# A change to a kernel

A Trainium2 kernel in Tile. Each change is traced through the code before it is run; then its result is given, and at the end why.

## The inputs

From the reference program:

~~~python
D_MODEL = 1024
BATCH = 1
SEQ = 256
DEPTH = 2
A_HEADS = 4
A_KEY_DIM = 128
A_VAL_DIM = 128
A_KEY_WIDTH = A_HEADS * A_KEY_DIM
A_WIDTH = A_HEADS * A_VAL_DIM
HGRN_CHUNK = 64
B_WIDTH = D_MODEL - A_WIDTH
B_BLOCKS = 8
B_BLOCK_DIM = B_WIDTH // B_BLOCKS
B_CONV = 4
RG_C = 8.0
C_HEADS = 16
C_HEAD_DIM = D_MODEL // C_HEADS
Q_BLOCK = 128
D_FF = 2816
FFN_CONV = 3
EPS = 1e-6
N_EVEN = (DEPTH + 1) // 2
N_ODD = DEPTH // 2
EVEN_SIZES = (A_KEY_WIDTH, A_KEY_WIDTH, A_WIDTH, A_WIDTH, B_WIDTH, B_WIDTH)
EVEN_IN = sum(EVEN_SIZES)
ODD_SIZES = (D_MODEL, D_MODEL, D_MODEL, C_HEADS)
ODD_IN = sum(ODD_SIZES)
CTX_LEN = 256
GRID_W = 64
NORM_EPS = 1e-6
HY_WIDTH = 1024
HY_SHORT = 3
HY_EMB = 33
HY_BANDS = (HY_EMB - 1) // 2
HY_HIDDEN = 64
HY_TARGET = 1e-2
HY_SHORT_DECAY_PCT = 0.3
HY_LONG_DECAY_PCT = 1.5
ATT_HEADS = 8
ATT_KV_HEADS = 2
HEAD_DIM = 128
ATT_WIDTH = ATT_HEADS * HEAD_DIM
ROPE_THETA = 10000.0
EVEN_MIX = HY_WIDTH + ATT_WIDTH
EVEN_IN_2 = sum(EVEN_SPLITS)
ML_V = 256
def setup_inputs(seed=0):
    out = dict(first_inputs(seed))
    for name, value in second_inputs(seed + 1).items():
        if name != "x":
            out[name + "_2"] = value
    return out
def setup_inputs(seed=0):
    import zlib
    import numpy as np
    out = dict(_drawn_inputs(seed))
    spreads = {}
    factors = {'hgrn_lb_logits': 8.0,
     'rg_ba': 8.0,
     'rg_bx': 8.0,
     'ffn_conv_b': 4.518,
     'b_mod_2': 2.692,
     'g_pre_2': 5.813,
     'g_post_2': 7.382,
     'e_conv_b_2': 8.0,
     'e_filt_freq_2': 8.0,
     'e_q_norm_2': 8.0,
     'e_k_norm_2': 8.0,
     'o_conv_b_2': 200.0,
     'o_head_norm_2': 139.481}
    for name, (base, spread) in spreads.items():
        noise = np.random.default_rng([zlib.crc32(name.encode()), seed]).standard_normal(out[name].shape)
        drawn = base * np.exp(spread * noise) if base else spread * noise
        out[name] = jnp.asarray(drawn.astype(out[name].dtype))
    for name, factor in factors.items():
        out[name] = (out[name] * factor).astype(out[name].dtype)
    return out
~~~

## The kernel

This version passes the check below. Parts that the changes do not touch are left out, as marked.

~~~python
from contextlib import ExitStack
import numpy as np
import concourse.bass as bass
import concourse.tile as tile
from concourse import mybir
F32 = mybir.dt.float32
F32R = mybir.dt.float32r
BF16 = mybir.dt.bfloat16
U32 = mybir.dt.uint32
ACT = mybir.ActivationFunctionType
ALU = mybir.AluOpType
AX = mybir.AxisListType
PSUM = bass.MemoryType.PSUM
P = 128
T = 256
D = 1024
EPS = 1e-6
VCOLS = [
# ... lines 19 to 21 left out
    ("gpre", 16), ("gpost", 16), ("cond", 16), ("bmod", 48), ("ecw", 72), ("ecb", 24),
    ("fb1", 1), ("ffr", 1), ("fb2", 1), ("hyb", 8), ("qn", 1), ("kn", 1),
    ("ocw", 48), ("ocb", 16), ("gateb", 1),
]
VOFF, _n = {}, 0
for _k, _c in VCOLS:
# ... lines 28 to 33 stand in the diff
    V, S, G, PE = nc.vector, nc.scalar, nc.gpsimd, nc.tensor
    cst = es.enter_context(tc.tile_pool(name="cst", bufs=1))
    class _Small:
        pools = {n: es.enter_context(tc.tile_pool(name=f"sm{n}", bufs=b)) for n, b in (("x", 6), ("c", 4))}
        cur = "x"
        def tile(self, *a, **k):
            return self.pools[self.cur].tile(*a, **k)
    sm = _Small()
    wx = es.enter_context(tc.tile_pool(name="wx", bufs=3))
    hx = es.enter_context(tc.tile_pool(name="hx", bufs=1))
    pp = es.enter_context(tc.tile_pool(name="pp", bufs=2, space=PSUM))
    def tt(o, a, b, op, eng=None):
        (eng or V).tensor_tensor(out=o, in0=a, in1=b, op=op)
    def tsc(o, a, s1, s2=None, op0=ALU.mult, op1=None, eng=None):
        if s2 is None:
            (eng or V).tensor_scalar(out=o, in0=a, scalar1=s1, scalar2=None, op0=op0)
        else:
            (eng or V).tensor_scalar(out=o, in0=a, scalar1=s1, scalar2=s2, op0=op0, op1=op1)
    def stt(o, a, s, b, op0, op1, **kw):
        V.scalar_tensor_tensor(out=o, in0=a, scalar=s, in1=b, op0=op0, op1=op1, **kw)
    def act(o, a, f, **kw):
# ... lines 55 to 60 stand in the diff
        PE.matmul(o, lhsT=l, rhs=r, start=start, stop=stop)
    def r3(o, ks):
        n = len(ks)
        for i, ((lh, ll), (rh, rl)) in enumerate(ks):
            mm(o, lh, rh, i == 0, False)
            mm(o, lh, rl, False, False)
# ... lines 67 to 74 left out
    ident = cst.tile([P, P], F32, name="ident")
# ... lines 76 to 82 left out
    def vc(name, i, n=1):
        o = VOFF[name] + i
        return vt[:, o:o + n]
    class Weights:
# ... lines 87 to 92 stand in the diff
            raw = p.tile([P, 1024], F32, name=f"{g}raw", tag=f"{g}raw", bufs=self.nraw)
            self.eng.dma_start(out=raw, in_=self.src[i])
            hi = p.tile([P, 1024], F32R, name=f"{g}hi", tag=f"{g}hi")
            lo = p.tile([P, 1024], F32R, name=f"{g}lo", tag=f"{g}lo")
            act(hi, raw, ACT.Copy)
            tt(lo, raw, f32(hi), ALU.subtract)
            return hi, lo
    def rstd(ss, n, mul):
        ms = sm.tile([P, 16], F32, name="ms")[:, 0:n]
        rs = sm.tile([P, 16], F32, name="rs")[:, 0:n]
        tsc(ms, ss, mul, EPS, ALU.mult, ALU.add)
        G.tensor_tensor(out=rs, in0=ms, in1=nhalf[:, 0:n], op=ALU.pow)
        return rs
# ... lines 106 to 112 stand in the diff
            n = xs[t] if inplace else pool.tile([P, D], F32, name=f"{tagx}xn", tag=f"{tagx}xn", bufs=2)
            tsc(n, xs[t], rs)
            xn.append(n)
        xh = hp.tile([P, 8, T], F32R, name=f"{htag}h", tag=f"{htag}h")
        xl = hp.tile([P, 8, T], F32R, name=f"{htag}l", tag=f"{htag}l")
        for j in range(4):
            pt = pp.tile([P, 2, T], F32, name="pt", tag=ps, bufs=4 if ps == "acc" else 2)
            for kk in range(2):
                for t in range(2):
# ... lines 122 to 128 stand in the diff
                    tsc(tmp[:, kk, :], pt[:, kk, :], scale(k), bias(k), ALU.mult, ALU.add)
                tt(xl[:, 2 * j:2 * j + 2, :], tmp, f32(xh[:, 2 * j:2 * j + 2, :]), ALU.subtract)
                continue
            for kk in range(2):
                k = 2 * j + kk
                sc = scale(k)
# ... lines 135 to 140 left out
    def projB(W, h, n=2, ps="mm"):
        p = pp.tile([P, 2, T], F32, name="pj", tag=ps, bufs=2)
        for m in range(n):
            hi, lo = W.next()
            r3(p[:, m, :], [((hi[:, k * P:(k + 1) * P], lo[:, k * P:(k + 1) * P]),
                             (h[0][:, k, :], h[1][:, k, :])) for k in range(8)])
        return p
    def projA(W, h, ps="mm"):
        p = pp.tile([P, 2, T], F32, name="pj", tag=ps, bufs=2)
        ws = [W.next(), W.next()]
        for t in range(2):
            r3(p[:, t, :], [((h[0][:, k, t * P:(t + 1) * P], h[1][:, k, t * P:(t + 1) * P]),
                             tuple(w[:, (k % 4) * T:(k % 4 + 1) * T] for w in ws[k // 4])) for k in range(8)])
# ... lines 154 to 183 stand in the diff
    def layer(fill_row, scale, bias, body):
        with tc.tile_pool(name="row", bufs=1, reuse_waits="tile") as pr:
            row = pr.tile([P, D], F32, name="grow")
            fill_row(row)
            h = norm_x(scale, bias)
            acc = body(h)
            with tc.tile_pool(name="pst", bufs=1, reuse_waits="tile") as pq:
# ... lines 191 to 196 left out
    def layer_hgrn(h):
        with tc.tile_pool(name="p1", bufs=1, reuse_waits="tile") as p1:
            W = Weights(A["w_e0"], wx, "x", 4, nc.sync)
# ... lines 200 to 203 left out
            mx, e = lb[:, 0], lb[:, 1:4]
# ... lines 205 to 311 left out
            mh = hx.tile([P, 8, T], F32R, name="hh", tag="hh")
# ... lines 313 to 340 left out
            for t in range(2):
# ... lines 342 to 348 left out
                sq = t4("sq", (P, 4, P), 1, "sq")
                act(sq, p, ACT.Square)
                ss = sm.tile([P, 4], F32, name="ss4")
                V.tensor_reduce(out=ss, in_=sq, axis=AX.X, op=ALU.add)
                rs = rstd(ss, 4, 1.0 / P)
# ... lines 354 to 356 left out
            for j in range(2):
                p = pp.tile([P, 2, T], F32, name="oTp", tag="acc", bufs=4)
                for m in range(2):
                    for t in range(2):
                        PE.transpose(p[:, m, t * P:(t + 1) * P], on[:, t, 2 * j + m, :], ident)
                for m in range(2):
                    i = 2 * j + m
                    act(mh[:, i, :], p[:, m, :], ACT.Identity, scale=hn2[:, i:i + 1])
                    stt(ml[:, i, :], p[:, m, :], hn2[:, i:i + 1], f32(mh[:, i, :]), ALU.mult, ALU.subtract)
# ... lines 366 to 373 stand in the diff
            Wu = Weights(A[f"w_up{l}"], wx, "x", 4, nc.sync)
            Wd = Weights(A[f"w_dn{l}"], wx, "x", 4, nc.sync)
            acc = []
            def half_(j, g):
                p = projB(Wu, h)
                c = pf.tile([P, 2, T], F32, name="hc", tag=f"hc{g}")
                for m in range(2):
                    i = 22 * g + 2 * j + m
                    act(c[:, m, :], p[:, m, :], ACT.Identity, scale=vc(f"fcw{l}", 88 + i), bias=vc(f"fcb{l}", i))
# ... lines 383 to 394 stand in the diff
                b = half_(j, 1)
                tt(a, a, b, ALU.mult)
# ... lines 397 to 406 stand in the diff
            dmask = p3.tile([P, P], BF16, name="dmask", bufs=1)
            G.dma_start(out=dmask, in_=A["cmin"])
            identb = p3.tile([P, P], BF16, name="identb", bufs=1)
            V.tensor_copy(identb, ident)
# ... lines 411 to 414 left out
            W = Weights(A["w_o1f"], wx, "x", 4, nc.sync)
            hi, lo = W.next()
            p = pp.tile([P, 2, T], F32, name="pj", tag="mm", bufs=2)
# ... lines 418 to 437 left out
            W = Weights(A["w_o1"], wx, "x", 4, nc.sync)
# ... lines 439 to 442 left out
            mh = p3.tile([P, 8, T], F32R, name="mh", bufs=1)
            ml = p3.tile([P, 8, T], F32R, name="ml", bufs=1)
            for j in range(8):
                p = projB(W, h)
                kT = p3.tile([P, T], F32, name="kT")
                qT = p3.tile([P, T], F32, name="qT")
                act(kT, p[:, 0, :], ACT.Copy)
                act(qT, p[:, 1, :], ACT.Copy, scale=0.125)
                po = pp.tile([P, 2, T], F32, name="po", tag="acc", bufs=4)
                for hh in range(2):
                    hd, r0 = 2 * j + hh, 64 * hh
                    rr = slice(r0, r0 + 64)
                    pl = pp.tile([P, 4, P], F32, name="pl", tag="acc", bufs=4)
# ... lines 456 to 462 left out
                    mx = sm.tile([P, 3], F32, name="mx")
# ... lines 464 to 467 left out
                    ex = p3.tile([P, 3, P], F32, name="ex")
                    sx = sm.tile([P, 2], F32, name="sx")
# ... lines 470 to 474 left out
                    pt = pp.tile([P, 4, P], F32, name="ptp", tag="acc", bufs=4)
                    for i in range(3):
                        PE.transpose(pt[:, i, :], ex[:, i, :], ident)
                    eT = p3.tile([P, 3, P], F32, name="eT")
                    act(eT, pt[:, 0:3, :], ACT.Copy)
                    vs = slice(hd * 64, hd * 64 + 64)
                    mm(po[rr, 0, :], v[:, 0, vs], flat(eT[:, 0:2, :]), True, False)
                    mm(po[rr, 0, P:T], v[:, 1, vs], eT[:, 2, :], False, True)
                act(mh[:, j, :], po[:, 0, :], ACT.Copy)
# ... lines 484 to 491 stand in the diff
        for n in range(6):
            p = pp.tile([P, 512], F32, name="mdp", tag="cx", bufs=2)
            i = 0
            for kp in range(4):
                hi, lo = W.next()
# ... lines 497 to 515 left out
    def gate_row(o, l, s, ps, halves=(0, 1)):
# ... lines 517 to 521 left out
    def hyena_filter():
        with tc.tile_pool(name="fp", reuse_waits="tile", bufs=1, side="right") as fp:
# ... lines 524 to 542 left out
            for b in range(4):
# ... lines 544 to 568 left out
                for nm, op in (("s", ALU.add), ("d", ALU.subtract)):
                    f_ = fp.tile([P, 2, T], F32, name="fsd")
                    tt(f_, hs[1], hs[0], op)
                    r_ = [fp.tile([P, 2, T], F32R, name=f"f{nm}{q}") for q in "hl"]
# ... lines 573 to 579 left out
    def dft(src, ty, ps="cx"):
        p = pp.tile([P, 2, T], F32, name="dfp", tag=ps, bufs=2)
        for kt in range(2):
            o = ty * T + kt * P
            r3(p[:, kt, :], [((dff[0][:, t, o:o + P], dff[1][:, t, o:o + P]), (src[0][:, t, :], src[1][:, t, :]))
                             for t in range(2)])
        return p
    class Stream:
        pass
    def conv3(st_, o, p, m, i, wname, bname, nt):
# ... lines 590 to 616 stand in the diff
                tt(b[:, t, :].rearrange("p (g w d) -> p g w d", w=2, d=32), sw,
                   s[:, t, :].rearrange("p (g w d) -> p g w d", w=2, d=32), ALU.mult)
# ... lines 619 to 625 stand in the diff
            if gain is None:
# ... lines 627 to 735 stand in the diff
            o, a, b = o[:, ::-1], a[:, ::-1], b[:, ::-1]
        V.tensor_tensor_scan(out=o, data0=a, data1=b, initial=init, op0=ALU.mult, op1=op1)
    def gates(W, h, pool, pj, tag):
        hi, lo = W.next()
        p = pp.tile([P, 2, T], F32, name="gtp", tag=pj, bufs=2)
# ... lines 741 to 749 left out
        act(u, u, ACT.Tanh, scale=0.5)
        act(u, u, ACT.Ln, scale=0.5, bias=half[0:64])
# ... lines 752 to 758 left out
    def ctx_states(h, W, pool, pj):
        B, u = gates(Weights(A["w_g"], cw, "c", 3, nc.sync), h, pool, pj, "cg")
        mx = pool.tile([64, 1], F32, name="cmx")
        V.tensor_reduce(out=mx, in_=u, axis=AX.X, op=ALU.max)
# ... lines 763 to 769 left out
        act(u, u, ACT.Exp, bias=nmx)
# ... lines 771 to 774 left out
        act(ac, p, ACT.Copy, scale=P ** -0.5)
        for hd in range(8):
# ... lines 777 to 792 left out
            pc = pp.tile([P, 2, T], F32, name="cC", tag=pj, bufs=2)
# ... lines 794 to 797 left out
            act(co, pc, ACT.Copy)
            nc.sync.dma_start(out=Cst[hd], in_=co)
            pn = pp.tile([P, 4], F32, name="cN", tag=pj, bufs=2)
            for d in range(2):
                for t in range(2):
# ... lines 803 to 839 stand in the diff
            nc.sync.dma_start(out=cap, in_=A["cap"])
            sel = l1.tile([P, 64], F32R, name="sel2")
            self_ = l1.tile([P, 64], F32, name="self2")
            nc.sync.dma_start(out=self_, in_=A["sel2"])
            V.tensor_copy(sel, self_)
            B, u = gates(Weights(A["w_g"], wx, "x", 4, nc.sync), h, l1, "mm", "lg")
# ... lines 846 to 854 left out
            for t in range(2):
                p = pp.tile([P, 3, 64], F32, name="clp", tag="cx", bufs=2)
                for i, src in enumerate((M, e[:, 0], e[:, 1])):
                    PE.transpose(p[:, i, :], src[:, t * P:(t + 1) * P], ident[0:64, 0:64])
                act(cl[:, t], p, ACT.Copy)
            us = l1.tile([P, T], F32R, name="us")
            act(us[0:64], u, ACT.Copy)
            tt(us[64:128], u, f32(us[0:64]), ALU.subtract)
# ... lines 863 to 869 stand in the diff
                for m in range(2):
                    conv3(None, qk[:, m, :], p, m, 8 * m + hd, "ocw", "ocb", 16)
                act(th, qk, ACT.Tanh, scale=0.5)
                stt(qk, th, 1.0, qk, ALU.add, ALU.mult)
                tsc(qk, qk, 0.5)
# ... lines 875 to 879 left out
                so = w2("so")
                act(so, p, ACT.Tanh, scale=0.5)
                p = projA(W, h)
                zg = w2("zg")
                act(zg, p, ACT.Tanh, scale=0.5)
                stt(zg, zg, 1.0, p, ALU.add, ALU.mult)
# ... lines 886 to 896 stand in the diff
                rsum = sm.tile([P, 2, 2], F32, name="rsum")
                for d in range(2):
                    c = 32 * d + hd
                    for t in range(2):
                        n = P if t == d else T
                        s0 = P if (d == 1 and t == 1) else 0
                        s1 = s0 + n
                        m0 = P if (d == 0 and t == 0) else 0
                        w = wt[d][:, t, s0:s1]
# ... lines 906 to 915 stand in the diff
                cs_ = lambda i: cl[:, :, i, :].rearrange("p t (d r) -> p t d r", d=2)[:, :, :, hd]
                den = sm.tile([P, 2, 2], F32, name="den")
                wi = sm.tile([P, 2, 2], F32, name="wi")
                tt(den, pn, cs_(2), ALU.mult)
# ... lines 920 to 923 left out
                V.reciprocal(out=den, in_=den)
                tt(wi, den, cs_(2), ALU.mult)
                for t in range(2):
                    a, b = wt[1 - t][:, t, :], wt[t][:, t, t * P:(t + 1) * P]
# ... lines 928 to 940 stand in the diff
                hh = w2("hh")
                ss = sm.tile([P, 2], F32, name="ss2")
                for t in range(2):
                    act(hh[:, t, :], pc[t][:, 0, :], ACT.Identity, scale=wi[:, t, 0:1])
                    stt(hh[:, t, :], pc[t][:, 1, :], wi[:, t, 1:2], hh[:, t, :], ALU.mult, ALU.add)
                tt(hh, pv, hh, ALU.add)
                stt(hh, so, 1.0, hh, ALU.add, ALU.mult)
                for t in range(2):
                    act(so[:, t, :], hh[:, t, :], ACT.Square, accum_out=ss[:, t:t + 1])
# ... lines 950 to 967 stand in the diff
    tc.cur_priority += 50000
    layer(from_dram(A["post"][1]), lambda k: vc("g1", k), None, lambda h: layer_ffn(0, h))
    p_x = tc.cur_priority
    tc.cur_priority = p_ctx
    sm.cur = "c"
    cper = es.enter_context(tc.tile_pool(name="cper", bufs=1, side="right"))
    ces = ExitStack()
    cw = ces.enter_context(tc.tile_pool(name="cw", reuse_waits="tile", bufs=2, side="right"))
    drp = es.enter_context(tc.tile_pool(name="drp", bufs=1, space=bass.MemoryType.DRAM))
    Hd = [drp.tile([P, 2, 2, T], F32, name=f"Hd{b}") for b in range(4)]
# ... lines 978 to 983 left out
    kv_ctx = (cper.tile([P, 2, T], F32, name="kTc"), cper.tile([P, 2, T], F32, name="vc"))
# ... lines 985 to 991 left out
    act(cs, c2, ACT.Tanh, scale=0.5)
# ... lines 993 to 999 left out
    for dst, nm in ((dff, "dff"), (dfi, "dfi")):
        raw = cw.tile([P, 1024], F32, name="craw", tag="craw", bufs=3)
        nc.sync.dma_start(out=raw, in_=A[nm])
        act(flat(dst[0]), raw, ACT.Copy)
        tt(flat(dst[1]), raw, f32(flat(dst[0])), ALU.subtract)
# ... lines 1005 to 1011 stand in the diff
            r = []
            for t in range(2):
                a = c4(f"xc{t}")
                nc.sync.dma_start(out=a, in_=A["ctx"][t * P:(t + 1) * P, :])
                r.append(a)
# ... lines 1017 to 1021 left out
        W = Weights(A["e_w"], cw, "c", 3, nc.sync)
        Wo = Weights(A["e_woc"], cw, "c", 3, nc.sync)
        y = [c4(f"y{t}") for t in range(2)]
        cur = []
        def mix(i, src):
            if i % 2 == 0:
                cur.clear()
                cur.extend([c0.tile([P, 4, T], F32R, name="cmh", bufs=1), c0.tile([P, 4, T], F32R, name="cml", bufs=1)])
            o = 2 * (i % 2)
            split((cur[0][:, o:o + 2, :], cur[1][:, o:o + 2, :]), src)
            if i % 2 == 1:
                for cb in range(4):
                    hi, lo = Wo.next()
                    p = pp.tile([P, 2, T], F32, name="cop", tag="cx", bufs=2)
                    for t in range(2):
                        r3(p[:, t, :], [((cur[0][:, k, t * P:(t + 1) * P], cur[1][:, k, t * P:(t + 1) * P]),
                                         (hi[:, k * T:(k + 1) * T], lo[:, k * T:(k + 1) * T])) for k in range(4)])
                    for t in range(2):
                        ys = y[t][:, cb * T:(cb + 1) * T]
                        if i == 1:
# ... lines 1042 to 1064 stand in the diff
        for t in range(2):
            if dbg and "xc" in dbg:
                nc.sync.dma_start(out=dbg["xc"][t * P:(t + 1) * P, :], in_=y[t])
        hctx = ctx_norm(y, 1)
    tc.cur_priority = p_x
    sm.cur = "x"
    layer(from_dram(A["post"][2]), lambda k: vc("g2", k), None, layer_fox)
    with tc.tile_pool(name="c1", reuse_waits="tile", bufs=1, side="right") as c1:
# ... lines 1073 to 1088 left out
def pack(I):
    o = {}
    vt = np.zeros((P, NV), np.float32)
    def col(name, vec, at=0):
# ... lines 1093 to 1115 left out
    q, f, v, g, xb, yb = (w[:, i * 512:(i + 1) * 512] for i in range(6))
# ... lines 1117 to 1133 left out
    J = {k[:-2]: v for k, v in I.items() if k.endswith("_2")}
# ... lines 1135 to 1155 left out
    tl = np.linspace(0.0, 1.0, T, dtype=f32)[:, None]
# ... lines 1157 to 1164 left out
    x0, x1, xv, gh = (_colmajor(w[:, i * D:(i + 1) * D]).reshape(4, 2, P, D) for i in range(4))
    q = _tokmajor(w[:, 4 * D:5 * D]).reshape(4, 2, P, D)
    kk, vv = _tokmajor(w[:, 5120:5376]), _tokmajor(w[:, 5376:5632])
    ga = _colmajor(w[:, 5632:]).reshape(4, 2, P, D)
    o["e_w"] = np.concatenate([kk, vv, np.concatenate([x1, xv, x0, gh], 1).reshape(32, P, D),
# ... lines 1170 to 1176 stand in the diff
    for half_, pv in enumerate((pos // 64, pos % 64)):
        a_ = pv.astype(f32)[:, None] * inv_f
        for w_ in range(2):
            sl = slice(64 * half_ + 32 * w_, 64 * half_ + 32 * w_ + 32)
            cos[:, sl] = np.cos(a_)
            sin[:, sl] = np.sin(a_) * (1 if w_ else -1)
    o["rope"] = np.stack([np.tile(c_, (1, 2)).reshape(2, P, T).transpose(1, 0, 2) for c_ in (cos, sin)])
    def partner(g_):
        return g_.reshape(2, 2, 32)[:, ::-1].reshape(P)
    o["qkg"] = np.stack([np.tile(z_, 2) for n_ in ("e_q_norm", "e_k_norm") for z_ in (J[n_][0], partner(J[n_][0]))])
# ... lines 1187 to 1207 left out
def kernel(**inputs):
# ... lines 1209 to 1212 left out
    arrays, A = {}, {}
    for name, a in pack({k: np.asarray(v) for k, v in inputs.items()}).items():
        arrays[f"in_{name}_dram"] = a
        A[name] = nc.dram_tensor(f"in_{name}_dram", a.shape, mybir.dt.from_np(a.dtype), kind="ExternalInput").ap()
# ... lines 1217 to 1221 left out
~~~

## The check

Each version is built for the chip and then run in the instruction-level simulator with its race detector on. The run must end, and the outputs must be finite and agree with the reference within bounds. A version can fail by a data race, a semaphore race, a deadlock, NaN or inf, wrong values, a read of memory that it has not written, or a refusal by the build. The simulator fills memory that was never written with NaN and refuses most reads of bytes that still belong to an earlier tile. Tile gives a tile its slot at its first write; tiles of one tag take their slots in the order in which the code first writes them, while other ready work may be reordered; a deadlock over slots is found when the kernel is built.

## Change 1, to the kernel above

~~~diff
--- before.py
+++ after.py
@@ -28,6 +28,7 @@
     VOFF[_k] = _n
     _n += _c
 NV = _n
+RINGS = {"acc": 4, "mm": 2, "cx": 2}
 def emit(tc, A, out, stop=99, dbg=None):
     nc = tc.nc
     es = ExitStack()
@@ -55,6 +56,8 @@
         S.activation(out=o, in_=a, func=f, **kw)
     def f32(a):
         return a.bitcast(F32)
+    def bank(ring, name, shape=(P, 2, T)):
+        return pp.tile(list(shape), F32, name=name, tag=ring, bufs=RINGS[ring])
     def flat(a):
         return a.rearrange("p a b -> p (a b)")
     def mm(o, l, r, start, stop):
@@ -87,6 +90,9 @@
         def __init__(self, src, pool, tag, nraw, eng):
             self.src, self.pool, self.tag, self.nraw, self.eng = src, pool, tag, nraw, eng
             self.i = 0
+        def at(self, i):
+            self.i = i
+            return self
         def next(self):
             i, p, g = self.i, self.pool, self.tag
             self.i += 1
@@ -106,7 +112,7 @@
     def norm_T(xs, pool, hp, tagx, scale, bias=None, ps="acc", htag="h", inplace=False):
         xn = []
         for t in range(2):
-            junk = pool.tile([P, D], BF16, name="junk", tag="w2")
+            junk = pool.tile([P, D], BF16, name="junk", tag="ya")
             ss = sm.tile([P, 1], F32, name="ss")
             act(junk, xs[t], ACT.Square, accum_out=ss)
             rs = rstd(ss, 1, 1.0 / D)
@@ -122,7 +128,7 @@
                     k = 2 * j + kk
                     PE.transpose(pt[:, kk, t * P:(t + 1) * P], xn[t][:, k * P:(k + 1) * P], ident)
             if bias is not None:
-                tmp = pool.tile([P, 2, T], F32, name="tmp", tag="w2")
+                tmp = pool.tile([P, 2, T], F32, name="tmp", tag="yb")
                 for kk in range(2):
                     k = 2 * j + kk
                     act(xh[:, k, :], pt[:, kk, :], ACT.Identity, scale=scale(k), bias=bias(k))
@@ -154,30 +160,35 @@
         return p
     def acc_new():
         return [[pp.tile([P, 512], F32, name=f"acc{t}{c}", tag="acc", bufs=4) for c in range(2)] for t in range(2)]
-    def down(acc, W, lh, ll, first, last):
-        hi, lo = W.next()
-        for t in range(2):
-            a, b = lh[:, t * P:(t + 1) * P], ll[:, t * P:(t + 1) * P]
-            for c in range(2):
-                wh, wl = hi[:, c * 512:(c + 1) * 512], lo[:, c * 512:(c + 1) * 512]
-                o = acc[t][c]
-                mm(o, a, wh, first, False)
-                mm(o, a, wl, False, False)
-                mm(o, b, wh, False, last)
+    def downs(acc, W, tiles, first, last):
+        n = len(tiles)
+        groups = [[i] for i in range(n)]
+        if last and n > 2:
+            groups = groups[:-3] + [[n - 3, n - 2, n - 1]]
+        for g in groups:
+            ws = [W.next() for _ in g]
+            for t in range(2):
+                for i, (hi, lo) in zip(g, ws):
+                    a, b = (z[:, t * P:(t + 1) * P] for z in tiles[i])
+                    for c in range(2):
+                        wh, wl = hi[:, c * 512:(c + 1) * 512], lo[:, c * 512:(c + 1) * 512]
+                        o = acc[t][c]
+                        mm(o, a, wh, first and i == 0, False)
+                        mm(o, a, wl, False, False)
+                        mm(o, b, wh, False, last and i == n - 1)
     def post_norm(acc, pool, grow, xs):
         for t in range(2):
             ss2 = sm.tile([P, 2], F32, name="ss2")
+            y = pool.tile([P, D], F32, name="pny", tag="pny", bufs=2)
             for c in range(2):
-                junk = pool.tile([P, D], BF16, name="xjunk", tag="xjunk", bufs=1)
-                act(junk[:, 0:512], acc[t][c], ACT.Square, accum_out=ss2[:, c:c + 1])
+                sl = slice(c * 512, (c + 1) * 512)
+                junk = pool.tile([P, 512], BF16, name="xjunk", tag="xjunk", bufs=1)
+                act(junk, acc[t][c], ACT.Square, accum_out=ss2[:, c:c + 1])
+                tt(y[:, sl], acc[t][c], grow[:, sl], ALU.mult)
             ss = sm.tile([P, 1], F32, name="ss")
             tt(ss, ss2[:, 0:1], ss2[:, 1:2], ALU.add)
             rs = rstd(ss, 1, 1.0 / D)
-            for c in range(2):
-                y = pool.tile([P, 512], F32, name="pny", tag="pny", bufs=2)
-                sl = slice(c * 512, (c + 1) * 512)
-                stt(y, acc[t][c], rs, grow[:, sl], ALU.mult, ALU.mult)
-                tt(xs[t][:, sl], xs[t][:, sl], y, ALU.add)
+            stt(xs[t], y, rs, xs[t], ALU.mult, ALU.add)
     def norm_x(scale, bias=None):
         with tc.tile_pool(name="nrm", bufs=2, reuse_waits="tile") as pn:
             return norm_T(x, pn, hx, "x", scale, bias)
@@ -366,8 +377,7 @@
             dump("oaT", f32(mh))
             W = Weights(A["w_eo0"], wx, "x", 4, nc.sync)
             acc = acc_new()
-            for i, k in enumerate((4, 5, 6, 7, 0, 1, 2, 3)):
-                down(acc, W, mh[:, k, :], ml[:, k, :], i == 0, i == 7)
+            downs(acc, W, [(mh[:, k, :], ml[:, k, :]) for k in (4, 5, 6, 7, 0, 1, 2, 3)], True, True)
             return acc
     def layer_ffn(l, h):
         with tc.tile_pool(name="pf", bufs=2, reuse_waits="tile") as pf:
@@ -383,12 +393,12 @@
                     for s in (1, 2):
                         stt(c[:, m, s:], p[:, m, :T - s], vc(f"fcw{l}", (2 - s) * 44 + i), c[:, m, s:], ALU.mult, ALU.add)
                 return c
-            def downs(j, gh, gl):
+            def back(js):
                 if not acc:
                     acc.extend(acc_new())
-                for m in range(2):
-                    down(acc, Wd, gh[:, m, :], gl[:, m, :], j == 0 and m == 0, j == 10 and m == 1)
-            prev = None
+                downs(acc, Wd, [(g_[:, m, :], l_[:, m, :]) for _, g_, l_ in js for m in range(2)],
+                      js[0][0] == 0, js[-1][0] == 10)
+            todo = []
             for j in range(11):
                 a = half_(j, 0)
                 act(a, a, ACT.Gelu_apprx_tanh)
@@ -397,10 +407,11 @@
                 gh = pf.tile([P, 2, T], F32R, name="gh")
                 gl = pf.tile([P, 2, T], F32R, name="gl")
                 split((gh, gl), a)
-                if prev:
-                    downs(*prev)
-                prev = (j, gh, gl)
-            downs(*prev)
+                if todo and j < 10:
+                    back(todo)
+                    todo = []
+                todo.append((j, gh, gl))
+            back(todo)
             return acc
     def layer_fox(h):
         with tc.tile_pool(name="p3", bufs=2, reuse_waits="tile") as p3:
@@ -484,8 +495,7 @@
                 tt(ml[:, j, :], po[:, 0, :], f32(mh[:, j, :]), ALU.subtract)
             W = Weights(A["w_oo1"], wx, "x", 4, nc.sync)
             acc = acc_new()
-            for k in range(8):
-                down(acc, W, mh[:, k, :], ml[:, k, :], k == 0, k == 7)
+            downs(acc, W, [(mh[:, k, :], ml[:, k, :]) for k in range(8)], True, True)
             return acc
     def adaln(l):
         W = Weights(A[f"w_mod{l}"], cw, "c", 3, nc.sync)
@@ -590,27 +600,22 @@
         act(o, p[:, m, :], ACT.Identity, scale=vc(wname, nt + i), bias=vc(bname, i))
         stt(o[:, 1:], p[:, m, :T - 1], vc(wname, i), o[:, 1:], ALU.mult, ALU.add)
         stt(o[:, :T - 1], p[:, m, 1:], vc(wname, 2 * nt + i), o[:, :T - 1], ALU.mult, ALU.add)
-    def gated(pool, p, name):
-        g = pool.tile([P, 2, T], F32, name=name, tag="w2")
-        act(g, p, ACT.Tanh, scale=0.5)
-        stt(g, g, 1.0, p, ALU.add, ALU.mult)
-        return g
-    def even_mixer(lat, h, W, pool, pj, pt, mix, rope=None):
-        def w2(name, dt=F32, **kw):
-            return pool.tile([P, 2, T], dt, name=name, tag="w2", **kw)
-        kT, vv = (kv_lat if lat else kv_ctx)
-        p = projA(W, h, pj)
-        sq = w2("sq")
-        act(sq, p, ACT.Square)
-        ss = sm.tile([P, 4], F32, name="ss4")
-        V.tensor_reduce(out=ss, in_=sq.rearrange("p t (h d) -> p (t h) d", h=2), axis=AX.X, op=ALU.add)
-        rs = rstd(ss, 4, 1.0 / P)
-        kn = w2("kn")
-        tt(kn.rearrange("p t (h d) -> p (t h) d", h=2), p.rearrange("p t (h d) -> p (t h) d", h=2),
-           rs[:, :, None].to_broadcast([P, 4, P]), ALU.mult)
+    def even_mixer(lat, h, W, tl, rings, mix, rope=None):
+        pj, pt, pa = rings
+        def gated(p, name):
+            g = tl(name)
+            act(g, p, ACT.Tanh, scale=0.5)
+            stt(g, g, 1.0, p, ALU.add, ALU.mult)
+            return g
+        def head_rstd(p):
+            sq = tl("sq")
+            act(sq, p, ACT.Square)
+            ss = sm.tile([P, 4], F32, name="ss4")
+            V.tensor_reduce(out=ss, in_=sq.rearrange("p t (h d) -> p (t h) d", h=2), axis=AX.X, op=ALU.add)
+            return rstd(ss, 4, 1.0 / P)
         def rotate(src, tabs):
             c, s = tabs
-            a, b = w2("ra"), w2("rb")
+            a, b = tl("ra"), tl("rb")
             tt(a, src, c, ALU.mult)
             for t in range(2):
                 sw = src[:, t, :].rearrange("p (g w d) -> p g w d", w=2, d=32)[:, :, ::-1, :]
@@ -619,7 +624,7 @@
             tt(a, a, b, ALU.add)
             return a
         def heads_T(o, src, gain):
-            p = pp.tile([P, 2, T], F32, name="hTp", tag=pt, bufs=2)
+            p = bank(pt, "hTp")
             for hh in range(2):
                 for t in range(2):
                     PE.transpose(p[:, hh, t * P:(t + 1) * P], src[:, t, hh * P:(hh + 1) * P], ident)
@@ -627,109 +632,129 @@
                 act(o, p, ACT.Copy)
             else:
                 act(o, p, ACT.Identity, scale=gain)
-        if lat:
-            kn = rotate(kn, rope[1])
-        heads_T(kT, kn, None if lat else vc("kn", 0))
-        p = projA(W, h, pj)
-        act(vv, p, ACT.Copy)
-        def hyena(b):
+        def KV():
+            kT, vv = (kv_lat if lat else kv_ctx)
+            p = projA(W.at(0), h, pj)
+            rs = head_rstd(p)
+            kn = tl("q")
+            tt(kn.rearrange("p t (h d) -> p (t h) d", h=2), p.rearrange("p t (h d) -> p (t h) d", h=2),
+               rs[:, :, None].to_broadcast([P, 4, P]), ALU.mult)
+            if lat:
+                kn = rotate(kn, rope[1])
+            heads_T(kT, kn, None if lat else vc("kn", 0))
+            p = projA(W, h, pj)
+            act(vv, p, ACT.Copy)
+        hy = [{} for _ in range(4)]
+        def conv(name, b, i):
             p = projB(W, h, 2, pj)
-            x1 = w2("x1")
+            o = tl(name)
             for m in range(2):
-                conv3(None, x1[:, m, :], p, m, 8 + 2 * b + m, "ecw", "ecb", 24)
+                conv3(None, o[:, m, :], p, m, 8 * i + 2 * b + m, "ecw", "ecb", 24)
+            return o
+        def S1(b):
+            W.at(4 + 8 * b)
+            x1 = conv("x1", b, 1)
+            g = hy[b]["g"] = conv("g", b, 2)
+            tt(g, g, x1, ALU.mult)
+        def S2(b):
+            W.at(8 + 8 * b)
+            x0 = hy[b]["x0"] = conv("x0", b, 0)
             p = projB(W, h, 2, pj)
-            g = w2("g")
+            s_ = gated(p, "sg")
+            stt(x0, s_, 0.5, x0, ALU.mult, ALU.mult)
+        def S3(b):
+            g = hy[b]["g"]
+            Hb = tl("Hb")
+            nc.sync.dma_start(out=Hb, in_=Hd[b])
+            p = bank(pt, "gTp")
             for m in range(2):
-                conv3(None, g[:, m, :], p, m, 16 + 2 * b + m, "ecw", "ecb", 24)
-            tt(g, g, x1, ALU.mult)
-            p = pp.tile([P, 2, T], F32, name="gTp", tag=pt, bufs=2)
-            for m in range(2):
                 for t in range(2):
                     PE.transpose(p[:, t, m * P:(m + 1) * P], g[:, m, t * P:(t + 1) * P], ident)
-            gT = (w2("gTh", F32R), w2("gTl", F32R))
+            gT = (tl("Yh", F32R), tl("Yl", F32R))
             act(gT[0], p, ACT.Copy)
             tt(gT[1], p, f32(gT[0]), ALU.subtract)
-            p = projB(W, h, 2, pj)
-            x0 = w2("x0")
-            for m in range(2):
-                conv3(None, x0[:, m, :], p, m, 2 * b + m, "ecw", "ecb", 24)
-            p = projB(W, h, 2, pj)
-            s_ = gated(pool, p, "sgh")
-            stt(x0, s_, 0.5, x0, ALU.mult, ALU.mult)
-            Hb = pool.tile([P, 2, 2, T], F32, name="Hb", tag="Hb", bufs=1)
-            nc.sync.dma_start(out=Hb, in_=Hd[b])
-            Y = []
+            Y = hy[b]["Y"] = []
             gc = dft(gT, 0, pt)
             gs = dft(gT, 1, pt)
             for i in range(2):
-                a, b_ = w2("ya"), w2("yb")
+                a, b_ = tl("ya"), tl("yb")
                 tt(a, gc, Hb[:, i], ALU.mult)
                 tt(b_, gs, Hb[:, 1 - i], ALU.mult)
                 tt(a, a, b_, ALU.add if i == 0 else ALU.subtract)
-                r_ = (w2("Yh", F32R), w2("Yl", F32R))
+                r_ = (tl("Yh", F32R), tl("Yl", F32R))
                 split(r_, a)
                 Y.append(r_)
-            p = pp.tile([P, 2, T], F32, name="yip", tag=pt, bufs=2)
+        def S4(b):
+            g, x0, Y = (hy[b][n] for n in ("g", "x0", "Y"))
+            p = bank(pt, "yip")
             for m in range(2):
                 ms = slice(m * P, (m + 1) * P)
                 r3(p[:, m, :], [((Y[ty][0][:, kt, ms], Y[ty][1][:, kt, ms]),
                                  (dfi[0][:, 2 * ty + kt, :], dfi[1][:, 2 * ty + kt, :]))
                                 for ty in range(2) for kt in range(2)])
-            u = w2("u")
+            u = tl("ya")
             for m in range(2):
                 i = 2 * b + m
                 act(u[:, m, :], p[:, m, :], ACT.Identity, scale=finv[:, i:i + 1])
                 stt(u[:, m, :], g[:, m, :], vc("hyb", i), u[:, m, :], ALU.mult, ALU.add)
             tt(u, u, x0, ALU.mult)
             mix(b, u)
-        def attention(j):
-            p = projA(W, h, pj)
-            sq = w2("sq")
-            act(sq, p, ACT.Square)
-            ss = sm.tile([P, 4], F32, name="ss4")
-            V.tensor_reduce(out=ss, in_=sq.rearrange("p t (h d) -> p (t h) d", h=2), axis=AX.X, op=ALU.add)
-            rs = rstd(ss, 4, 1.0 / P)
-            rq = sm.tile([P, 4], F32, name="rq")
+        at = [{} for _ in range(4)]
+        def A1(j):
+            p = projA(W.at(36 + 4 * j), h, pj)
+            rs = head_rstd(p)
+            rq = at[j]["rq"] = sm.tile([P, 4], F32, name="rq")
             tsc(rq, rs, P ** -0.5)
             if lat:
                 q = rotate(p, rope[0])
             else:
-                q = w2("q")
+                q = tl("q")
                 act(q, p, ACT.Copy)
-            qT = w2("qT")
+            qT = at[j]["qT"] = tl("qT")
             heads_T(qT, q, None if lat else vc("qn", 0))
             p = projB(W, h, 2, pj)
-            ga = gated(pool, p, "sga")
+            at[j]["ga"] = gated(p, "ga")
+        def A2(j, ring=None):
+            r = ring or pa
+            rq, qT, ga = (at[j][n] for n in ("rq", "qT", "ga"))
             kvh = j // 2
             keys = [(kv_lat, 0), (kv_lat, 1), (kv_ctx, 0), (kv_ctx, 1)] if lat else [(kv_ctx, 0), (kv_ctx, 1)]
             nk = len(keys)
-            po = pp.tile([P, 2, T], F32, name="pov", tag="acc" if lat else pj, bufs=4 if lat else 2)
+            groups = [[0], [1]] if lat else [[0, 1]]
+            eTs = []
             for hh in range(2):
-                eT = pool.tile([P, nk, T], F32, name="eT", tag="eT", bufs=2 if lat else 1)
-                for t in range(2):
-                    pl = pp.tile([P, 4, P], F32, name="plg", tag="acc" if lat else pj, bufs=4 if lat else 2)
-                    for i in range(nk // 2):
-                        mm(flat(pl[:, 2 * i:2 * i + 2, :]), qT[:, hh, t * P:(t + 1) * P], keys[2 * i][0][0][:, kvh, :], True, True)
-                    mx = sm.tile([P, 1], F32, name="amx")
-                    nb = sm.tile([P, 1], F32, name="anb")
-                    V.tensor_reduce(out=mx, in_=flat(pl[:, 0:nk, :]), axis=AX.X, op=ALU.max)
-                    rc = rq[:, 2 * t + hh:2 * t + hh + 1]
-                    stt(nb, mx, -1.0, rc, ALU.mult, ALU.mult)
-                    ex = pool.tile([P, nk, P], F32, name="ex", tag="ex", bufs=2)
-                    sx = sm.tile([P, 1], F32, name="asx")
-                    act(flat(ex), flat(pl[:, 0:nk, :]), ACT.Exp, scale=rc, bias=nb, accum_out=sx)
+                eT = tl("eT")
+                eTs.append(eT)
+                for ts in groups:
+                    n = len(ts)
+                    pl = bank(r, "plg", (P, n, nk * P))
+                    for x_, t in enumerate(ts):
+                        for i in range(nk // 2):
+                            mm(pl[:, x_, i * T:(i + 1) * T], qT[:, hh, t * P:(t + 1) * P], keys[2 * i][0][0][:, kvh, :], True, True)
+                    mx = sm.tile([P, 2], F32, name="amx")[:, 0:n]
+                    sx = sm.tile([P, 2], F32, name="asx")[:, 0:n]
+                    V.tensor_reduce(out=mx, in_=pl, axis=AX.X, op=ALU.max, negate=True)
+                    ex = tl("ex")
+                    for x_, t in enumerate(ts):
+                        rc = rq[:, 2 * t + hh:2 * t + hh + 1]
+                        tt(mx[:, x_:x_ + 1], mx[:, x_:x_ + 1], rc, ALU.mult)
+                        act(ex[:, x_, :], pl[:, x_, :], ACT.Exp, scale=rc, bias=mx[:, x_:x_ + 1], accum_out=sx[:, x_:x_ + 1])
                     V.reciprocal(out=sx, in_=sx)
-                    tsc(flat(ex), flat(ex), sx)
-                    pe = pp.tile([P, 4, P], F32, name="ptt", tag="acc" if lat else pj, bufs=4 if lat else 2)
-                    for i in range(nk):
-                        PE.transpose(pe[:, i, :], ex[:, i, :], ident)
-                    act(eT[:, :, t * P:(t + 1) * P], pe[:, 0:nk, :], ACT.Copy)
+                    for x_ in range(n):
+                        tsc(ex[:, x_, :], ex[:, x_, :], sx[:, x_:x_ + 1])
+                    pe = bank(r, "ptt", (P, nk, n * P))
+                    for x_ in range(n):
+                        for i in range(nk):
+                            PE.transpose(pe[:, i, x_ * P:(x_ + 1) * P], ex[:, x_, i * P:(i + 1) * P], ident)
+                    act(eT[:, :, ts[0] * P:(ts[-1] + 1) * P], pe, ACT.Copy)
+            po = bank(r, "pov")
+            for hh in range(2):
                 for i, (kv, kt) in enumerate(keys):
-                    mm(po[:, hh, :], kv[1][:, kt, kvh * P:(kvh + 1) * P], eT[:, i, :], i == 0, i == nk - 1)
-            u = w2("uo")
+                    mm(po[:, hh, :], kv[1][:, kt, kvh * P:(kvh + 1) * P], eTs[hh][:, i, :], i == 0, i == nk - 1)
+            u = tl("uo")
             stt(u, ga, 0.5, po, ALU.mult, ALU.mult)
             mix(4 + j, u)
-        return hyena, attention
+        return KV, S1, S2, S3, S4, A1, A2
     kv_lat = []
     def scan(o, a, b, init, op1, rev=False):
         if rev:
@@ -803,37 +828,55 @@
                     mm(pn[:, d:d + 1], ak[:, d, t, :], ones1, t == 0, t == 1)
             act(Nst[:, hd], pn[:, 0:2], ACT.Copy)
     def lat_even(h):
-        with tc.tile_pool(name="l0", bufs=10, reuse_waits="tile") as l0:
-            kv_lat.extend((l0.tile([P, 2, T], F32, name="kTl", bufs=1), l0.tile([P, 2, T], F32, name="vl", bufs=1)))
+        with tc.tile_pool(name="l0", bufs=1, reuse_waits="tile") as l0:
+            bufs = {"x1": 2, "g": 3, "x0": 2, "sg": 1, "Yh": 2, "Yl": 2, "ya": 2, "yb": 2, "q": 1, "ra": 1,
+                    "rb": 1, "qT": 2, "ga": 2, "uo": 1, "Hb": 1, "eT": 2, "ex": 2}
+            def tl(name, dt=F32):
+                shape = {"Hb": [P, 2, 2, T], "eT": [P, 4, T], "ex": [P, 1, 512]}.get(name, [P, 2, T])
+                tag = {"sq": "sg"}.get(name, name)
+                return l0.tile(shape, dt, name=name, tag=tag, bufs=bufs[tag])
+            kv_lat.extend((l0.tile([P, 2, T], F32, name="kTl"), l0.tile([P, 2, T], F32, name="vl")))
             tabs = []
-            gr = l0.tile([P, 4, T], F32, name="gain", bufs=1)
-            nc.sync.dma_start(out=gr, in_=A["qkg"].partition_broadcast(P))
+            gr = tl("Hb")
+            nc.sync.dma_start(out=gr.rearrange("p a b t -> p (a b) t"), in_=A["qkg"].partition_broadcast(P))
             for i in range(2):
                 r_ = []
                 for q in range(2):
-                    t_ = l0.tile([P, 2, T], F32, name=f"rope{i}{q}", bufs=1)
+                    t_ = l0.tile([P, 2, T], F32, name=f"rope{i}{q}")
                     nc.sync.dma_start(out=t_, in_=A["rope"][q])
-                    tt(t_, t_, gr[:, None, 2 * i + q, :].to_broadcast([P, 2, T]), ALU.mult)
+                    tt(t_, t_, gr[:, i, q:q + 1, :].to_broadcast([P, 2, T]), ALU.mult)
                     r_.append(t_)
                 tabs.append(r_)
-            mh = l0.tile([P, 16, T], F32R, name="mh", bufs=1)
-            ml = l0.tile([P, 16, T], F32R, name="ml", bufs=1)
+            mh = l0.tile([P, 16, T], F32R, name="mh")
+            ml = l0.tile([P, 16, T], F32R, name="ml")
             def mix(i, src):
                 split((mh[:, 2 * i:2 * i + 2, :], ml[:, 2 * i:2 * i + 2, :]), src)
-            hy, at = even_mixer(True, h, Weights(A["e_w"], wx, "x", 4, nc.sync), l0, "mm", "cx", mix, tabs)
-            for b in range(4):
-                hy(b)
-            for j in range(4):
-                at(j)
+            KV, S1, S2, S3, S4, A1, A2 = even_mixer(True, h, Weights(A["e_w"], wx, "x", 4, nc.sync), tl,
+                                                    ("mm", "cx", "acc"), mix, tabs)
+            KV()
+            S1(0)
+            A1(0)
+            S2(0)
+            for i in range(1, 4):
+                S1(i)
+                S3(i - 1)
+                A1(i)
+                A2(i - 1)
+                S2(i)
+                S4(i - 1)
             Wo = Weights(A["e_wo"], wx, "x", 4, nc.sync)
+            S3(3)
             acc = acc_new()
-            for k in range(16):
-                down(acc, Wo, mh[:, k, :], ml[:, k, :], k == 0, k == 15)
+            ks = [0, 1, 2, 3, 4, 5, 8, 9, 10, 11, 12, 13, 6, 7, 14, 15]
+            tiles = [(mh[:, k, :], ml[:, k, :]) for k in ks]
+            A2(3, "mm")
+            S4(3)
+            downs(acc, Wo, tiles, True, True)
             return acc
     def lat_odd(h):
         with tc.tile_pool(name="l1", bufs=1, reuse_waits="tile") as l1:
-            def w2(name, shape=(P, 2, T), dt=F32):
-                return l1.tile(list(shape), dt, name=name, tag="w2", bufs=12)
+            def w2(name):
+                return l1.tile([P, 2, T], F32, name=name, tag=name, bufs=1 if name in ("th", "aT", "hh") else 2)
             hn = l1.tile([P, 2048], F32, name="hn")
             nc.sync.dma_start(out=hn, in_=A["hn"].partition_broadcast(P))
             cap = l1.tile([P, 2, T], F32, name="cap")
@@ -863,7 +906,7 @@
             mh = l1.tile([P, 16, T], F32R, name="mh")
             ml = l1.tile([P, 16, T], F32R, name="ml")
             W = Weights(A["o_wl"], wx, "x", 4, nc.sync)
-            def head(hd):
+            def proj(hd):
                 p = projB(W, h)
                 qk = w2("qk")
                 th = w2("th")
@@ -886,11 +929,13 @@
                 stt(zg, zg, 0.25, hn[:, None, hd * T:(hd + 1) * T].to_broadcast([P, 2, T]), ALU.mult, ALU.mult)
                 Cs = l1.tile([P, 2, T], F32, name="Cs", tag="Cs", bufs=2)
                 nc.sync.dma_start(out=Cs, in_=Cst[hd])
-                pu = pp.tile([P, 2, T], F32, name="pu", tag="cx", bufs=2)
+                return q, k, v, so, zg, Cs
+            def mixer(hd, ring, q, k, v, so, zg, Cs):
+                pu = bank("cx", "pu")
                 for d in range(2):
                     c = 32 * d + hd
                     mm(pu[:, d, :], sel[:, c:c + 1].to_broadcast([P, P]), us, True, True)
-                ps_ = pp.tile([P, 2, T], F32, name="ps", tag="cx", bufs=2)
+                ps_ = bank("cx", "ps")
                 for t in range(2):
                     mm(ps_[:, t, :], q[:, t * P:(t + 1) * P], k, True, True)
                 wt = [w2("wt0"), w2("wt1")]
@@ -906,10 +951,10 @@
                         stt(w, pu[:, d, s0:s1], cl[:, t, 0, c:c + 1], cap[:, d, m0:m0 + n], ALU.subtract, ALU.min)
                         act(w, w, ACT.Exp)
                         stt(w, ps_[:, t, s0:s1], P ** -0.5, w, ALU.mult, ALU.mult, accum_out=rsum[:, t, d:d + 1])
-                pn = pp.tile([P, 2, 2], F32, name="pn", tag="mm", bufs=2)
+                pn = bank("cx", "pn", (P, 2, 2))
                 pc = []
                 for t in range(2):
-                    pc_ = pp.tile([P, 2, T], F32, name="pc", tag="acc", bufs=4)
+                    pc_ = bank(ring, "pc")
                     mm(flat(pc_), q[:, t * P:(t + 1) * P], flat(Cs), True, True)
                     mm(pn[:, t, :], q[:, t * P:(t + 1) * P], Nst[:, hd], True, True)
                     pc.append(pc_)
@@ -928,13 +973,13 @@
                     tsc(a, a, den[:, t, 1 - t:2 - t])
                     a = a[:, t * P:(t + 1) * P]
                     stt(a, b, den[:, t, t:t + 1], a, ALU.mult, ALU.add)
-                pa = pp.tile([P, 2, T], F32, name="pa", tag="acc", bufs=4)
+                pa = bank(ring, "pa")
                 for t in range(2):
                     for s_ in range(2):
                         PE.transpose(pa[:, s_, t * P:(t + 1) * P], wt[1 - t][:, t, s_ * P:(s_ + 1) * P], ident)
                 aT = w2("aT")
                 act(aT, pa, ACT.Copy)
-                pv = pp.tile([P, 2, T], F32, name="pv", tag="acc", bufs=4)
+                pv = bank(ring, "pv")
                 for t in range(2):
                     for s_ in range(2):
                         mm(pv[:, t, :], aT[:, s_, t * P:(t + 1) * P], v[:, s_, :], s_ == 0, s_ == 1)
@@ -950,18 +995,21 @@
                 rs = rstd(ss, 2, 0.25 / T)
                 for t in range(2):
                     stt(hh[:, t, :], hh[:, t, :], rs[:, t:t + 1], zg[:, t, :], ALU.mult, ALU.mult)
-                po = pp.tile([P, 2, T], F32, name="pho", tag="acc", bufs=4)
+                po = bank(ring, "pho")
                 for f in range(2):
                     for t in range(2):
                         PE.transpose(po[:, f, t * P:(t + 1) * P], hh[:, t, f * P:(f + 1) * P], ident)
                 act(mh[:, 2 * hd:2 * hd + 2, :], po, ACT.Copy)
                 tt(ml[:, 2 * hd:2 * hd + 2, :], po, f32(mh[:, 2 * hd:2 * hd + 2, :]), ALU.subtract)
+            prev = proj(0)
             for hd in range(8):
-                head(hd)
-            Wo = Weights(A["o_wo"], wx, "x", 4, nc.sync)
-            acc = acc_new()
-            for k in range(16):
-                down(acc, Wo, mh[:, k, :], ml[:, k, :], k == 0, k == 15)
+                cur = proj(hd + 1) if hd < 7 else None
+                if hd == 7:
+                    Wo = Weights(A["o_wo"], wx, "x", 4, nc.sync)
+                    acc = acc_new()
+                mixer(hd, "acc" if hd < 7 else "mm", *prev)
+                prev = cur
+            downs(acc, Wo, [(mh[:, k, :], ml[:, k, :]) for k in range(16)], True, True)
             return acc
     layer(from_dram(A["post"][0]), lambda k: vc("g0", k), None, layer_hgrn)
     p_ctx = tc.cur_priority
@@ -1005,7 +1053,7 @@
     hyena_filter()
     adaln(1)
     hc = ces.enter_context(tc.tile_pool(name="hc", reuse_waits="tile", bufs=1, side="right"))
-    with tc.tile_pool(name="c0", reuse_waits="tile", bufs=10, side="right") as c0:
+    with tc.tile_pool(name="c0", reuse_waits="tile", bufs=1, side="right") as c0:
         def c4(name):
             return c0.tile([P, D], F32, name=name, tag="c4", bufs=2)
         def load_ctx():
@@ -1042,23 +1090,43 @@
                             act(ys, p[:, t, :], ACT.Copy)
                         else:
                             tt(ys, p[:, t, :], ys, ALU.add)
-        hy, at = even_mixer(False, h, W, c0, "cx", "cx", mix)
-        for b in range(4):
-            hy(b)
-        for j in range(4):
-            at(j)
+        tags = {"x1": ("x1", 1), "sg": ("x1", 1), "sq": ("x1", 1), "uo": ("x1", 1), "g": ("g", 2), "qT": ("g", 2),
+                "x0": ("x0", 2), "ga": ("x0", 2), "ya": ("ya", 1), "yb": ("yb", 1), "q": ("yb", 1),
+                "Yh": ("Yh", 2), "Yl": ("Yl", 2), "eT": ("Yh", 2), "ex": ("Yl", 2), "Hb": ("Hb", 1)}
+        def tl(name, dt=F32):
+            tag, n = tags[name]
+            return c0.tile([P, 2, 2, T] if name == "Hb" else [P, 2, T], dt, name=name, tag=tag, bufs=n)
+        KV, S1, S2, S3, S4, A1, A2 = even_mixer(False, h, W, tl, ("cx", "cx", "cx"), mix)
+        KV()
+        S1(0)
+        S2(0)
+        for b in range(1, 4):
+            S1(b)
+            S3(b - 1)
+            S2(b)
+            S4(b - 1)
+        A1(0)
+        S3(3)
+        S4(3)
+        A1(1)
+        A2(0)
+        A1(2)
+        A2(1)
+        A1(3)
+        A2(2)
+        A2(3)
         rs = []
         for t in range(2):
-            junk = c0.tile([P, D], BF16, name="junk", tag="w2")
+            junk = c0.tile([P, D], BF16, name="junk", tag="ya")
             ss = sm.tile([P, 1], F32, name="ss")
             act(junk, y[t], ACT.Square, accum_out=ss)
             rs.append(rstd(ss, 1, 1.0 / D))
         for c in range(2):
             cs = slice(c * 512, (c + 1) * 512)
-            gr = c0.tile([P, 512], F32, name="gr", tag="w2")
+            gr = c0.tile([P, 512], F32, name="gr", tag="x1")
             gate_row(gr, 0, 1, "cx", (c,))
             for t in range(2):
-                xs = c0.tile([P, 512], F32, name="xcs", tag="w2")
+                xs = c0.tile([P, 512], F32, name="xcs", tag="g", bufs=2)
                 nc.sync.dma_start(out=xs, in_=A["ctx"][t * P:(t + 1) * P, cs])
                 stt(y[t][:, cs], y[t][:, cs], rs[t], gr, ALU.mult, ALU.mult)
                 tt(y[t][:, cs], y[t][:, cs], xs, ALU.add)
@@ -1170,7 +1238,7 @@
                                np.concatenate([q, ga], 1).reshape(16, P, D)])
     w = J["e_w_out"][0]
     o["e_woc"] = w.reshape(4, 4, P, 4, T).transpose(0, 3, 2, 1, 4).reshape(16, P, D)
-    o["e_wo"] = w.reshape(16, P, D)
+    o["e_wo"] = w.reshape(16, P, D)[[0, 1, 2, 3, 4, 5, 8, 9, 10, 11, 12, 13, 6, 7, 14, 15]]
     pos = np.arange(T)
     inv_f = (10000.0 ** (-np.arange(32, dtype=f32) / 32)).astype(f32)
     cos, sin = np.zeros((T, P), f32), np.zeros((T, P), f32)
~~~

### Trace

1. Hunks in order.
- `RINGS` and `bank` wrap `pp.tile` over the tags acc/mm/cx. `Weights.at` sets the block index.
- `norm_T` scratch moves from tag `w2` to `ya` and `yb`.
- `down` becomes `downs`, which groups the last three weight blocks. `post_norm` forms `y = acc*grow` over a [P,1024] tile.
- The FFN holds back `todo`. The mixers call `downs`.
- `even_mixer` splits into KV, S1 to S4, A1 and A2, with a tile function `tl`. Softmax uses `negate=True`.
- `lat_even` gets per-name tags and an interleaved order. `lat_odd` splits into `proj` and `mixer`, and head 7 uses ring `mm`.
- The context path gets shared tags in `c0`. `pack` permutes `e_wo`.

2. `downs` with n=8: groups [0]..[4], then [5,6,7]. The last group calls `W.next()` three times. `wx` has `bufs=3`, so three `xhi` and three `xlo` slots are exactly enough, and nothing else draws from those tags inside the group. Start is `first and i == 0`, reached once per (t, c). The final flag falls on i=n-1, the last element of the group. Each of the four acc banks sees one start and then only accumulation. The first matmul clears the 2 KiB bank's bits, as the Trainium skill's PSUM page requires for a group.

3. FFN trips.
- j=0: `todo=[0]`.
- j=1: `back([0])` with first=True and two tiles, then `todo=[1]`.
- j=9: `back([8])`.
- j=10: the `j < 10` test skips, so `todo=[9,10]` and the final `back` has four tiles, groups [0],[1,2,3], last=True.

`gh` and `gl` have two slots. At j=10 tile 8 has been consumed, so 9 and 10 fit. Wd indices advance 0..21 in order. The inner `downs` is renamed `back`, so the outer function is reached.

4. `post_norm`: both halves of `y` are written before `stt(xs[t], y, rs, xs[t], ALU.mult, ALU.add)`. The value is acc*grow*rs + x, as before. ScalarE and VectorE both read each acc bank, and Tile serializes a bank used by two engines. `pny` grows by 4 KiB and `xjunk` shrinks by 1 KiB, inside a pool opened after the body's pools close.

5. Weight indices: KV uses 0..3 and S1(b) uses 4+8b..7+8b. S2(b) uses 8+8b..11+8b, and A1(j) uses 36+4j..39+4j. `pack` lays out kk, vv, then per b x1, xv, x0, gh, then per j q, ga, two blocks each. Starts 4 and 36=4+32 agree. `conv` offsets 8i+2b+m with i=1,2,0 equal the old 8+, 16+ and 0+.

6. `lat_even` slots.
- `gain` borrows `Hb` as [P,2,2,T]. `gr[:, i, q:q+1, :]` is row 2i+q of the four, equal to the old `2 * i + q`. The tables are read out before S3(0) needs the slot.
- `g` has 3 slots and at most two are live (S1(i) before S4(i-1)). `x0` has 2: x0(i-1) and x0(i).
- Could `Yh` jam with two slots? gTh takes one and Yh0 the second. Yh1 needs gTh's, which the matmuls of `gc` and `gs` release; both stand before the loop. Y(i-1) ends at S4(i-1), before S3(i). No cycle.
- `qT` and `ga`: A1(i) precedes A2(i-1), two live, two slots. `rq` is similar.
- PSUM `cx`: `gTp` is drained before `gs` needs its slot, and `gc` and `gs` fill the two until both products finish.

7. Attention. `tensor_reduce(... negate=True)` gives -max into [P,n] from [P,n,nk*P], and `tt` by `rc` gives the old bias. Latent: n=1, pl (P,1,512), one bank. Context: n=2, nk=2, pl (P,2,256), also 2 KiB. Two start matmuls in one bank write disjoint columns and each is complete alone, so cleared bits lose no data. `pe` covers all of `eT[:, :, ts]`; hh=0 then hh=1 run as consecutive groups in `po`. The printed lines do not show the builder's handling of `negate`; nothing visible is against it.

8. Tail: `ks` is 0-5, 8-13, 6, 7, 14, 15, sixteen entries, and the `e_wo` index list is the same. S4(3) writes blocks 6,7 and A2(3,"mm") writes 14,15; both stand before `downs`. acc tiles take slots only at first write, inside `downs`. `e_woc` still uses unpermuted `w`.

9. Context tags, all in `c0`.
- `x1` (1): x1 dies at `tt(g, g, x1)`, sg at the x0 update, sq at the reduce, uo at `mix`.
- `g` (2): at A1(0) live tiles are g(3) and qT(0), g(2) having died in S4(2). A1(1) follows S4(3). A1(2) follows A2(0).
- `x0`/`ga`: the same count.
- `eT` in `Yh` and `ex` in `Yl`: two each, and Y(3) is finished by S4(3).
- `cmh` pairs: mix 0,1; 2,3; 4,5; 6,7 in that order.
- `ya`, `yb` hold 2 KiB tiles in every use, including `junk` (1024 bf16). The tail's `gr` and `xcs` are 2 KiB too.

All rings are `cx`: `gc` and `gs` drain before S2's projections.

10. `lat_odd`. `proj(hd+1)` runs beside `mixer(hd)`: two live qk/so/zg/Cs against two slots. `th`, `aT` and `hh` have one slot and die inside one head. Lines making v and splitting q, k are left out. `cx`: pu and ps_ die once `wt` is formed, before `pn`, and those reads do not need `pn`.

11. Head 7 on `mm`, two slots: pc0 and pc1 fill both and `pa` needs a third. Does a pc release depend on `pa`? Its readers are `act(hh[:, t, :], pc[t][:, 0, :], ... wi)` and the following `stt`. They need `wi`, made from `pn`, `rsum` and `cl`, and `hh`, free after head 6. Neither needs `aT` or `pv`, although they stand later in code. Ready work may move ahead, so pc0 and pc1 release, then `pa` and `pv` take slots, then `po`. This closes on data dependence.

12. Space: `l0` was 84 KiB: w2 20, kTl/vl 4, gain 4, ropes 8, mh/ml 32, Hb 4, eT 8, ex 4. It is now 64 for the `tl` tags plus 44, so 108 KiB. With wx 40, h pair 16, x 8 and row 4 that is about 176 KiB of roughly 208. The remaining constants are left out, so the total cannot be formed. `c0` shrinks.

13. Forecast: every index, slot count and operand traced closes. The riskiest access is head 7's `pa` on the two-slot `mm` ring, closed by `act(hh[:, t, :], pc[t][:, 0, :], ...)` depending only on `wi`. The unsummed 24 KiB growth in `l0` is the remaining doubt. A pass is expected.

Verdict before the run: it passes the check (chance of passing: 77 in 100).

### Result

The version passed the check.

## Why change 1 passed

A near version deadlocked:

~~~text
DeadlockException: Deadlock detected!
Tile qT_6339 (needed by I-6345, InstActivation from kernel.py::56) is waiting for a slot of tag 'g' of pool 'c0' (bufs=2); all of that tag's slots are held by g_5836, qT_6140.
Tile yip_6410 (needed by I-6411, InstMatmult from kernel.py::64) is waiting for a slot of tag 'cx' of pool 'pp' (bufs=2); all of that tag's slots are held by hTp_6340, pj_6346.
Tile ga_6407 (needed by I-6408, InstActivation from kernel.py::56) is waiting for a slot of tag 'x0' of pool 'c0' (bufs=2); all of that tag's slots are held by ga_6208, x0_5960.
[cut]
~~~

From that version to this one:

~~~diff
--- before.py
+++ after.py
@@ -1108,6 +1108,6 @@
         A1(0)
         S3(3)
+        S4(3)
         A1(1)
-        S4(3)
         A2(0)
         A1(2)
~~~

Deciding rules: the check text says Tile gives a slot at first write, and tiles of one tag are first written in code order; the message shows the full rings.

The context path is tightest around A1(1). Tag `g` has two slots in `c0`, shared by `g` and `qT`; `x0` has two, shared by `x0` and `ga`. After A1(0) and S3(3) they hold g(3), qT(0) and x0(3), ga(0). Only S4(3) last reads g(3) and x0(3), through `stt(u[:, m, :], g[:, m, :], ...)` and `tt(u, u, x0, ALU.mult)`. Here `S4(3)` precedes `A1(1)`, so `yip` takes its `cx` slot first and both tiles die in time.

The near version put `A1(1)` first. Its `hTp_6340` and `pj_6346` filled the two `cx` slots. `hTp_6340` could drain only into `qT_6339`, which waited on `g_5836` and `qT_6140`. `pj_6346` could drain only through `ga_6407`, which waited on `ga_6208` and `x0_5960`. `yip_6410`, which S4(3) needs to free `g_5836` and `x0_5960`, waited for `cx`. The cycle closes. Mapping the ids to block 3 and attention blocks 0 and 1 follows from code order. The build found it, so no program existed.

On a chip. No chip run of this version is shown, and a pass in the simulator leaves that open.

The trace in hindsight. The forecast was right. Step 9 decided it: "A1(1) follows S4(3)" is the line the near version broke. It counted `g` and `x0` correctly but did not follow the third leg, the two `cx` slots. The last step named head 7's `mm` ring as riskiest; the near run points at the context ring instead, though step 11's count of two slots and a third tile stands.

Recounted: `l0` 84 to 108 KiB, the sum of 176 KiB, the `downs` groups and the weight starts all hold. 

Step 10 leaned on left-out lines for `v`, and step 11 partly for `wi`. The pass settles these doubts for the checker, with the handling of `negate=True` and the space growth.

To carry over. When a change interleaves stages that share small slot rings, list the live tiles of every shared tag at each stage call, PSUM ring included. Check that the stage holding the last read of an old tile is issued before a stage that fills the ring it needs, where that ring's tiles can drain only into the old tile's slot.
